# A change to a kernel

A Trainium2 kernel in raw Bass. Each change is traced through the code before it is run; then its result is given, and at the end why.

## The inputs

From the reference program:

~~~python
D_MODEL = 1024
BATCH = 1
SEQ = 512
DEPTH = 2
GRID_W = 64
CTX_LEN = 256
HEAD_DIM = 64
ROPE_THETA = 10000.0
Q_BLOCK = 128
RMS_EPS = 1e-6
H_A = 8
NOPE_A = 64
ROPE_A = 32
V_A = 64
Q_LORA = 384
KV_LORA = 256
H_B = 8
KV_B = 2
G_B = H_B // KV_B
AB_IN = Q_LORA + KV_LORA + ROPE_A + H_B * HEAD_DIM + 2 * KV_B * HEAD_DIM
AB_OUT = H_A * V_A + H_B * HEAD_DIM
H_C = 16
WIN_R = 8
WIN_C = 16
C_WIDTH = H_C * HEAD_DIM
N_GROUPS = 4
EXPERTS_PER_GROUP = 8
N_EXPERTS = N_GROUPS * EXPERTS_PER_GROUP
TOP_K = 2
D_EXPERT = 512
MOE_BLOCK = 128
N_EVEN = (DEPTH + 1) // 2
N_ODD = DEPTH // 2
RET_HEADS = 4
RET_HEAD_DIM = 128
RET_CHUNK = 128
DSA_HEADS = 8
DSA_HEAD_DIM = 64
DSA_PATTERNS = ((128, 1), (512, 4), (2048, 16))
DSA_BLOCK = 128
T5_BUCKETS = 32
T5_MAX_DIST = 2048
MLSTM_HEADS = 4
MLSTM_HEAD_DIM = 256
MLSTM_CHUNK = 128
MLSTM_CONV = 4
D_FF = 2816
FFN_CONV = 3
LN_EPS = 1e-5
DEEPNORM_ALPHA = (2.0 * DEPTH) ** 0.25
DEEPNORM_BETA = (8.0 * DEPTH) ** -0.25
N_ODD_2 = DEPTH // 2
def setup_inputs(seed=0):
    out = dict(first_inputs(seed))
    for name, value in second_inputs(seed + 1).items():
        if name != "x":
            out[name + "_2"] = value
    return out
def setup_inputs(seed=0):
    import zlib
    import numpy as np
    out = dict(_drawn_inputs(seed))
    spreads = {}
    factors = {'norm_mix': 2.919,
     'mla_q_norm': 5.634,
     'mla_kv_norm': 3.095,
     'gqa_q_norm': 6.619,
     'gqa_k_norm': 6.248,
     'na_rpb': 8.0,
     'moe_b_rg': 8.0,
     'moe_b_re': 4.073,
     'rel_bias_2': 6.45,
     'odd_conv_w_2': 5.348,
     'ffn_conv_b_2': 8.0}
    for name, (base, spread) in spreads.items():
        noise = np.random.default_rng([zlib.crc32(name.encode()), seed]).standard_normal(out[name].shape)
        drawn = base * np.exp(spread * noise) if base else spread * noise
        out[name] = __import__('jax').numpy.asarray(drawn.astype(out[name].dtype))
    for name, factor in factors.items():
        out[name] = (out[name] * factor).astype(out[name].dtype)
    return out
~~~

## The kernel

This version passes the check below. Parts that the changes do not touch are left out, as marked.

~~~python
import math
from contextlib import ExitStack
import numpy as np
import concourse.bass as bass
from concourse import mybir
F32 = mybir.dt.float32
F32R = mybir.dt.float32r
I32 = mybir.dt.int32
ACT = mybir.ActivationFunctionType
ALU = mybir.AluOpType
AX = mybir.AxisListType
PART = 128
BANK = 512
D = 1024
DC = D // PART
CTX, SEQ = 256, 512
TOK = CTX + SEQ
CTX_T, SEQ_T, TOK_T = CTX // PART, SEQ // PART, TOK // PART
# ... lines 19 to 24 left out
H_B, KV_B, HEAD = 8, 2, 64
# ... lines 26 to 31 left out
RET_H, RET_D = 4, 128
# ... lines 33 to 35 left out
ML_H, ML_D, ML_CONV = 4, 256, 4
# ... lines 37 to 46 left out
PARAM_BLOCKS = (
# ... lines 48 to 81 left out
def shape_constants():
    k = {}
    k["ident"] = np.eye(PART, dtype=np.float32)
# ... lines 85 to 143 left out
        self.slot, self.source, self.ring, self.after = slot, source, ring, after
class Ready:
    def __init__(self, ahead):
        self.ahead, self.ring, self.after = ahead, None, None
class Product:
    def __init__(self, operands, shape, take, load, engine, finish):
        self.operands, self.shape, self.take, self.load, self.engine, self.finish = operands, shape, take, load, engine, finish
class Ahead:
    def __init__(self, P, pieces, into=None):
# ... lines 153 to 161 left out
class FirstSlab:
    def __init__(self, nc, P, first, sb, sem):
        self.nc, self.P, self.first = nc, P, first
        self.hi, self.lo = (sb(f"first_{part}", [PART, DC, HALF_SLAB], F32R) for part in ("hi", "lo"))
        self.rounded, self.split = sem("first_rounded"), sem("first_split")
    def pool(self, pool):
        raw = raw_slab(self.P, 0)
        self.first.wait(pool)
        self.nc.gpsimd.tensor_copy(self.hi[:], raw).then_inc(self.rounded, 1)
        pool.wait_ge(self.rounded, 1)
        self.nc.gpsimd.tensor_tensor(self.lo[:], raw, self.hi[:].bitcast(F32), ALU.subtract).then_inc(self.split, 1)
# ... lines 173 to 178 left out
        self.eng, self.sem, self.n = eng, sem, 0
# ... lines 180 to 194 left out
    def sem(name):
        sems.append(nc.alloc_semaphore(f"{tag}_{name}"))
        return sems[-1]
    return sb, ps, sem
def load_stage(nc, A, K, P, ada):
    with ExitStack() as ctx:
        sb, ps, sem = scope(nc, ctx, "load")
        tokens = sb("tokens", [PART, TOK_T, D])
# ... lines 203 to 211 left out
        def _(sp):
            nonlocal n_const
            for name, tile in (("ident", P.ident), ("ones", P.ones), ("pick", P.pick)):
# ... lines 215 to 232 left out
        used = [sum(n for _, n in entries) for entries in PARAM_BLOCKS]
        n_turns = TOK_T * 2 + len(PARAM_BLOCKS)
        def take(n):
# ... lines 236 to 239 left out
            return P.cols[:, b * PART:b * PART + used[b]], turned[n % 4][:, 0, 0:used[b]]
# ... lines 241 to 265 left out
        def _(pe):
            pe.wait_ge(const_in, n_const)
            pe.wait_ge(tokens_in, 32)
            for n in range(n_turns):
                if n >= 4:
                    pe.wait_ge((act_done, dve_done)[n % 2], (n - 4) // 2 + 1)
                if n < TOK_T * 2:
                    t, half = n // 2, n % 2
                    for c in range(4):
                        at = (half * 4 + c) * PART
                        last = nc.tensor.transpose(turned[n % 4][:, c, :], tokens[:, t, at:at + PART], P.ident[:])
                else:
# ... lines 278 to 280 left out
                    last = nc.tensor.transpose(turned[n % 4][:, 0, 0:used[b]], rows[0:used[b], b, :],
                                               P.ident[0:used[b], 0:used[b]])
# ... lines 283 to 294 left out
class Conditioning:
    GROUP = 4 * BANK
    GROUPS = DEPTH * 6 * D // (4 * BANK)
    def __init__(self, nc, A, P):
        self.nc, self.A, self.P = nc, A, P
        self.used, self.copied, self.turned, self.biased, self.scaled = (
            nc.alloc_semaphore("ada_" + n) for n in ("used", "copied", "turned", "biased", "scaled"))
# ... lines 302 to 315 left out
    def fetch(self, sp, u):
        g, c = divmod(u, DC)
        l, part = divmod(g, 3)
        if self.reuses[u] is not None:
            sp.wait_ge(self.used, 4 * (self.reuses[u] + 1))
        sp.dma_start(self.slot[u], self.A["w_ada"][l, c * PART:(c + 1) * PART, part * self.GROUP:(part + 1) * self.GROUP]
                     ).then_inc(self.into[u], 16)
    def multiply(self, pe, u):
# ... lines 324 to 327 left out
        for q in range(4):
            self.nc.tensor.matmul(self.acc[g % 2][q * QUAD:(q + 1) * QUAD, :], self.P.cond[:, c, :],
                                  self.slot[u][:, q * BANK:(q + 1) * BANK], start=c == 0, stop=c == DC - 1).then_inc(self.used, 1)
    def copy(self, act, g):
        act.wait_ge(self.used, 4 * DC * (g + 1))
# ... lines 333 to 335 left out
    def turn(self, pe, g):
# ... lines 337 to 339 left out
        for j in range(4):
            last = self.nc.tensor.transpose(self.turned_ps[:, j, :], self.rows[:, j * PART:(j + 1) * PART], self.P.ident[:])
        last.then_inc(self.turned, 1)
    def bias(self, dve, g):
        l, part = divmod(g, 3)
        P, V, n = self.P, self.nc.vector, self.GROUP // PART
# ... lines 346 to 351 left out
        if part != 1:
# ... lines 353 to 355 left out
            V.scalar_tensor_tensor(P.scale[:, l, which, :, :], P.mod[:, l, sc * DC:(sc + 1) * DC, :], 1.0,
# ... lines 357 to 376 left out
        self.nc, self.P, self.ada, self.gained = nc, P, ada, sem
# ... lines 378 to 384 left out
        P = self.P
# ... lines 386 to 404 left out
def norm_stage(nc, P, tag, jobs, eps, center=False, ahead=None, beside=None, group=None, squares_in=None, slab=None):
    C, n_tok = DC, sum(j.n for j in jobs)
    with ExitStack() as ctx:
        sb, ps, sem = scope(nc, ctx, tag)
# ... lines 409 to 442 left out
        def _(act):
# ... lines 444 to 451 left out
            nc.scalar.activation(root[:], total[:, 0:n_tok // QUADS], ACT.Sqrt, scale=inv_n, bias=P.eps[:, eps:eps + 1]).then_inc(rooted, 1)
            if group is not None:
                group.scalar(act)
            for n, j in enumerate(jobs):
                if j.bias is not None:
                    for c, dst in enumerate(j.dst):
                        act.wait_ge(scaled, n * C + c + 1)
                        nc.scalar.activation(dst, dst, ACT.Identity, bias=j.bias[c]).then_inc(shifted, 1)
# ... lines 460 to 517 left out
    n_tok, RING = TOK, 3
    m = n_tok // QUADS
    with ExitStack() as ctx:
        sb, ps, sem = scope(nc, ctx, tag)
# ... lines 522 to 576 left out
def modulate_jobs(P, l, which, spans):
    return [NormJob(
# ... lines 579 to 581 left out
        gain=[P.scale[:, l, which, c, w:w + 1] for c in range(DC)],
        bias=[P.mod[:, l, 3 * which * DC + c, w:w + 1] for c in range(DC)],
        size=D,
# ... lines 585 to 591 left out
    def __init__(self, slab, operands, shape, take, engine=None, finish=None):
        self.slab, self.operands, self.shape, self.take, self.engine, self.finish = slab, operands, shape, take, engine, finish
def split_stage(nc, P, tag, x, slabs, products, first, engines=("act", "dve"), banks=8, beside=None, slab=None):
    n_x = x.shape[-1]
    with ExitStack() as ctx:
        sb, ps, sem = scope(nc, ctx, tag)
# ... lines 598 to 600 left out
        bank = [ps(f"bank{b}", [PART, BANK]) for b in range(banks)]
# ... lines 602 to 704 left out
def half_slabs(P, w, first=0):
# ... lines 706 to 711 left out
def feature_slab(nc, products, slab, dst, spans, scale=None, func=None):
    for j in range(HALF_SLAB // PART):
        for t in spans:
            out = dst(j)[:, t]
            products.append(SplitProduct(
                slab, lambda w, x, j=j, t=t: [(w[:, c, j * PART:(j + 1) * PART], x[:, c, t]) for c in range(DC)],
                (PART, t.stop - t.start), activated(nc, out, func) if func else copy_to(nc, out, scale), "act" if func else None))
# ... lines 719 to 723 left out
def product_stage(nc, P, tag, loads, products, engines=("act", "dve"), banks=8, ahead=None, beside=None):
    with ExitStack() as ctx:
        sb, ps, sem = scope(nc, ctx, tag)
        bank = [ps(f"bank{b}", [PART, BANK]) for b in range(banks)]
# ... lines 728 to 797 left out
def copy_to(nc, dst, scale=None):
    def take(engine, result, link):
        if engine == "act":
            return nc.scalar.activation(dst, result, ACT.Copy, scale=1.0 if scale is None else scale)
        if scale is None:
            return nc.vector.tensor_copy(dst, result)
        return nc.vector.tensor_scalar(dst, result, scale, None, ALU.mult)
# ... lines 805 to 832 left out
        sb, ps, sem = scope(nc, ctx, tag)
# ... lines 834 to 884 left out
def attention_stage(nc, P, tag, turns, ahead=None, tables=None, store=None, also=None, windows=None):
    PIECE = 4
    N = len(turns)
    most = max(t.keys for t in turns)
    banks = -(-most // BANK)
    RING = 1 + banks
    biased = turns[0].bias is not None
    pieces = [-(-2 * t.chunks // PIECE) for t in turns]
    before = [sum(pieces[:k]) for k in range(N + 1)]
    group = [sum(t.first for t in turns[:k + 1]) - 1 for k in range(N)]
# ... lines 895 to 898 left out
    with ExitStack() as ctx:
        sb, ps, sem = scope(nc, ctx, tag)
# ... lines 901 to 907 left out
        mixed = ps("mixed", [PART, BANK])
# ... lines 909 to 932 left out
        def _(pe):
# ... lines 934 to 945 left out
            def turn(k):
                C = turns[k].chunks
                for p in range(pieces[k]):
# ... lines 949 to 951 left out
                    for m in span(k, p):
# ... lines 953 to 955 left out
                        last = nc.tensor.transpose(turned[n % RING][:, m % PIECE, :], probs[s][:, c * PART:(c + 1) * PART], P.ident[:])
                    last.then_inc(turned_ready, 1)
            def mix(k):
                t = turns[k]
                pe.wait_ge(turned_taken, before[k + 1])
                if t.first and group[k]:
                    pe.wait_ge(mixed_taken, group[k])
                for c in range(t.chunks):
                    for s in range(2):
                        last = nc.tensor.matmul(mixed[s * HEAD:(s + 1) * HEAD, t.at * PART:(t.at + 1) * PART], t.v(s, c),
                                                probs_t[k % 2][:, s * t.chunks + c, :], start=c == 0, stop=c == t.chunks - 1)
                        if c == t.chunks - 1:
                            last.then_inc(mixed_ready, 1)
            score(0)
            for k in range(N):
                if k + 1 < N:
                    score(k + 1)
                turn(k)
                if k:
                    mix(k - 1)
            mix(N - 1)
        @block.scalar
        def _(act):
            def exponent(k, s):
# ... lines 980 to 984 left out
                nc.scalar.activation(raised[s][:, 0:t.keys], src[:, 0:t.keys], ACT.Exp, bias=top[:, s:s + 1], scale=-1.0 if biased else 1.0,
# ... lines 986 to 993 left out
            def take_mixed(k):
                if turns[k].out is not None:
                    act.wait_ge(mixed_ready, 2 * k + 2)
                    nc.scalar.activation(turns[k].out, mixed[:, 0:(turns[k].at + 1) * PART], ACT.Copy).then_inc(mixed_taken, 1)
            exponent(0, 0)
            exponent(0, 1)
            for k in range(N):
                take_piece(k, 0)
                if k + 1 < N:
# ... lines 1003 to 1008 left out
            take_mixed(N - 1)
        @block.vector
        def _(dve):
# ... lines 1012 to 1040 left out
            for k in range(N):
                if biased:
                    for s in range(2):
                        normalise(k, s)
                        if k + 1 < N:
                            find_top(k + 1, s)
                else:
                    normalise(k, 0)
                    normalise(k, 1)
                    if k + 1 < N:
# ... lines 1051 to 1154 left out
        P.o = P.h
# ... lines 1156 to 1168 left out
        sb, _, sem = scope(nc, ctx, "l0w")
        windows = WindowRows(nc, A, K, P, sb, sem)
        attention_stage(nc, P, "attn", turns, ahead, store=distances, also=lambda sp: clear_rows(P, sp), windows=windows)
def ab_out_slabs(P, w):
# ... lines 1173 to 1177 left out
    return [pieces(n) for n in range(D // HALF_SLAB)]
# ... lines 1179 to 1185 left out
    split_stage(nc, P, tag, o, slabs, products, first, engines=("dve",))
# ... lines 1187 to 1193 left out
    RING = 18
    OWN = 13
    def __init__(self, n_tok):
        last = N_EXPERTS - FIXED
# ... lines 1198 to 1237 left out
class ExpertWeights:
    def __init__(self, nc, A, P, l, plan, sb, sem):
        self.nc, self.A, self.l, self.plan = nc, A, l, plan
        self.raw = [sb(f"raw{n}", [PART, PIECE])[:] for n in range(plan.OWN - 1)]
        self.raw += [P.h[:].rearrange("p c n -> p (c n)")[:, n * PIECE:(n + 1) * PIECE] for n in range(3)]
        self.raw += [P.ahead[:].rearrange("p c n -> p (c n)")[:, n * PIECE:(n + 1) * PIECE] for n in range(2)]
        self.late = sb("late", [PART, PIECE])[:]
        self.raw.append(self.late)
        self.raw_in = [sem(f"raw_in{n}") for n in range(plan.RING)]
    def load(self, sp, slot, e, k, into):
# ... lines 1248 to 1252 left out
        sp.dma_start(self.raw[slot], source[:, part * PIECE:(part + 1) * PIECE]).then_inc(into, 16)
# ... lines 1254 to 1259 left out
    def piece(self, rank, k):
        return self.raw[self.plan.at[rank, k] % self.plan.RING]
# ... lines 1262 to 1267 left out
        self.earlier, self.count, self.slot = (sb(n, [PART, PART]) for n in ("earlier", "count", "slot"))
# ... lines 1269 to 1284 left out
def expert_stage(nc, A, K, P, l, first_tok, spans):
    n_tok = TOK - first_tok
    NT = n_tok // PART
    plan = ExpertPlan(n_tok)
    EXTRA, BLOCKS, MAIN, N = plan.extra, plan.blocks, plan.main, plan.count
    AHEAD, LAST = FIXED * PIECES, N_EXPERTS - FIXED
    PAIRS = -(-N // 2)
    LOGITS = RouteInputs.LOGITS
    tag = f"moe{l}"
    with ExitStack() as ctx:
        sb, _, sem = scope(nc, ctx, tag)
        weights = ExpertWeights(nc, A, P, l, plan, sb, sem)
        inputs = RouteInputs(A, K, l, plan, weights, sb, sem)
        raw = weights.raw
        slot_token = sb("slot_token", [PART, BLOCKS], I32)
        row_of = sb("row_of", [PART, NT, 2], I32)
        weight = sb("weight", [PART, NT, 2])
# ... lines 1302 to 1305 left out
        rows_in = [sb(f"rows_in{n}", [PART, D]) for n in range(2)]
# ... lines 1307 to 1316 left out
        def visits_of(m):
            return range(2 * m, min(2 * m + 2, N))
# ... lines 1319 to 1327 left out
        def route():
            with ExitStack() as ctx:
# ... lines 1330 to 1333 left out
                turned = [ps(f"turned{n}", [PART, D]) for n in range(2)]
# ... lines 1335 to 1345 left out
                before = sb("before", [PART, NT + 1, N_EXPERTS])
# ... lines 1347 to 1403 left out
                def _(pe):
# ... lines 1405 to 1411 left out
                    for h, taken in enumerate((logits_t_act, logits_t_dve)):
                        pe.wait_ge(taken, 1)
                        rows = slice(h * TURN, h * TURN + LOGITS)
                        for t in range(NT // 2):
                            last = nc.tensor.transpose(logits_ps[h][:, t, :], logits_t[rows, t * PART:(t + 1) * PART], P.ident[rows, rows])
                        last.then_inc(logits_ready, 1)
                    def row(t):
# ... lines 1419 to 1423 left out
                        for c in range(DC):
                            last = nc.tensor.transpose(turned[t % 2][:, c * PART:(c + 1) * PART], P.h[:, c, at:at + PART], P.ident[:])
# ... lines 1426 to 1482 left out
                def _(dve):
# ... lines 1484 to 1521 left out
                    link(V.reciprocal(weight[:, :, 0], share[:, 1, :]))
                    link(V.tensor_tensor(weight[:, :, 1], weight[:, :, 0], gap[:], ALU.mult))
# ... lines 1524 to 1600 left out
        def blocks_run():
            with ExitStack() as ctx:
# ... lines 1603 to 1612 left out
                used, feats_ready, feats_taken = sem("used"), sem("feats_ready"), sem("feats_taken")
                silu_ready, hidden_ready = sem("silu_ready"), sem("hidden_ready")
                columns_ready, columns_taken, result_copied = sem("columns_ready"), sem("columns_taken"), sem("result_copied")
                def turn_rows(n):
                    by_chunk = rows_in[n][:].rearrange("t (p c) -> t c p", c=DC)
                    for c in range(DC):
                        last = nc.tensor.transpose(feats_ps[:, c, :], by_chunk[:, c, :], P.ident[:])
                    return last
                def turn_hidden(n):
                    by_chunk = hidden[n][HIGH, :].rearrange("t (p c) -> t c p", c=EC)
                    for c in range(EC):
                        last = nc.tensor.transpose(columns_ps[:, c, :], by_chunk[:, c, :], P.ident[HIGH, HIGH])
                    return last
                QUARTER, FEW = D_EXPERT // 2, slice(0, SMALL)
                def turn_hidden_small(n):
                    by_chunk = hidden[n][HIGH, 0:QUARTER].rearrange("t (p c) -> t c p", c=EC)
                    for c in range(EC):
                        last = nc.tensor.transpose(columns_ps[LOW, c, :], by_chunk[:, c, :], P.ident[HIGH, HIGH])
                    return last
                def wide_half_small(n, x, gate, up, h):
                    for c in range(4 * h, 4 * h + 4):
                        for q, weight in enumerate((gate, gate, up, up)):
                            at = (c % 4) * D_EXPERT + q % 2 * QUARTER
                            last = nc.tensor.matmul(wide_ps[n][q * SMALL:(q + 1) * SMALL, 0:QUARTER], x[:, c, :], weight[:, at:at + QUARTER],
                                                    start=c == 0, stop=c == DC - 1)
                    return last
                def down_half_small(n, rows, j):
                    for c in range(2 * j, 2 * j + 2):
                        for q in range(4):
                            at = (c % 2) * D + q * QUARTER
                            last = nc.tensor.matmul(result_ps[n][q * SMALL:(q + 1) * SMALL, 0:QUARTER], columns[n][:, c, FEW], rows[:, at:at + QUARTER],
                                                    start=c == 0, stop=c == EC - 1)
                    return last
                def wide_half(n, x, gate, up, h):
                    for c in range(4 * h, 4 * h + 4):
                        at = slice((c % 4) * D_EXPERT, (c % 4 + 1) * D_EXPERT)
                        nc.tensor.matmul(wide_ps[n][LOW, :], x[:, c, :], gate[:, at], start=c == 0, stop=c == DC - 1)
                        last = nc.tensor.matmul(wide_ps[n][HIGH, :], x[:, c, :], up[:, at], start=c == 0, stop=c == DC - 1)
                    return last
                def down_half(n, rows, j):
                    for c in range(2 * j, 2 * j + 2):
                        at = (c % 2) * D
                        nc.tensor.matmul(result_ps[n][LOW, :], columns[n][:, c, :], rows[:, at:at + BANK], start=c == 0, stop=c == EC - 1)
                        last = nc.tensor.matmul(result_ps[n][HIGH, :], columns[n][:, c, :], rows[:, at + BANK:at + D], start=c == 0, stop=c == EC - 1)
                    return last
                def take_silu(n, cols=D_EXPERT):
                    return nc.scalar.activation(hidden[n][HIGH, 0:cols], wide_ps[n][LOW, 0:cols], ACT.Silu)
                def take_hidden(n, cols=D_EXPERT):
                    return nc.vector.tensor_tensor(hidden[n][HIGH, 0:cols], hidden[n][HIGH, 0:cols], wide_ps[n][HIGH, 0:cols], ALU.mult)
                def wide_cols(s):
                    return QUARTER if plan.visits[s].small else D_EXPERT
                def columns_until(s):
                    return sum(2 if v.small else 1 for v in plan.visits[:s + 1])
                x_weights, x_stored, x_done = sem("x_weights"), sem("x_stored"), sem("x_done")
                x_gathered = P.pool_sems[l][4]
                x_index, x_turned, x_act = sem("x_index"), sem("x_turned"), sem("x_act")
                x_wide, x_silu, x_hidden, x_result = sem("x_wide"), sem("x_silu"), sem("x_hidden"), sem("x_result")
                x_rows, index_seen = sem("x_rows"), sem("index_seen")
# ... lines 1671 to 1681 stand in the diff
                        eng.wait_ge(stored[n], 16 * len(range(n, N, 2)))
                @block.sync
                def _(sp):
                    e, loaded = None, None
                    for n in range(plan.RING - 1, len(plan.order)):
                        if plan.order[n][0] != loaded:
                            loaded = plan.order[n][0]
                            e = chosen_expert(loaded)
                        if n >= plan.RING:
                            sp.wait_ge(used, plan.freed[plan.order[n - plan.RING]])
                        weights.fetch(sp, n, e)
                    sp.wait_ge(used, 4 * N)
                    extras = nc.sync.value_load(n_extra[0:1, 0:1], min_val=0, max_val=EXTRA)
                    with sp.Fori(0, EXTRA) as i:
                        with sp.If(extras > i):
                            e = nc.sync.value_load(extra_expert[0:1, bass.ds(i, 1)], min_val=0, max_val=N_EXPERTS - 1)
                            for k in range(PIECES):
                                weights.load(sp, k, e, k, x_weights)
                            sp.wait_ge(x_act, i * 3 + 3)
                            rows = P.y_dram[bass.ds((i + MAIN) * SLOTS, SLOTS), :]
                            sp.dma_start(rows[:, 0:BANK], result[0][LOW, :]).then_inc(x_stored, 16)
                            sp.dma_start(rows[:, BANK:D], result[0][HIGH, :]).then_inc(x_stored, 16)
                            sp.wait_ge(x_stored, i * 32 + 32)
                            sp.sem_inc(x_done, 1)
                @block.gpsimd
                def _(pool):
# ... lines 1708 to 1711 left out
                            nc.gpsimd.indirect_dma_start(y_quarters, bass.IndirectOffsetOnAxis(ap=quarter_rows[:, at:at + 1], axis=0),
                                                         result[s % 2][:, 0:QUARTER], None,
                                                         bounds_check=4 * MAIN * SLOTS - 1, oob_is_err=False).then_inc(stored[s % 2], 16)
                        else:
                            nc.gpsimd.indirect_dma_start(y_halves, bass.IndirectOffsetOnAxis(ap=half_rows[:, at:at + 1], axis=0), result[s % 2][:], None,
                                                         bounds_check=2 * MAIN * SLOTS - 1, oob_is_err=False).then_inc(stored[s % 2], 16)
                    extras = nc.gpsimd.value_load(n_extra[0:1, 0:1], min_val=0, max_val=EXTRA)
                    for s in range(N):
                        m = s // 2 + 2
                        if s % 2 == 0 and m < PAIRS:
                            pool.wait_ge(feats_ready, m - 1)
                            gather_pair(m)
                        if s:
                            store(s - 1)
                    store(N - 1)
                    pool.wait_ge(feats_ready, PAIRS)
                    pool.sem_inc(x_done, 1)
                    with pool.Fori(0, EXTRA) as i:
                        with pool.If(extras > i):
                            nc.gpsimd.tensor_copy(token_now[:], slot_token[0:SLOTS, bass.ds(i + MAIN, 1)]).then_inc(x_index, 1)
                            pool.wait_ge(x_index, i + 1)
                            pool.sem_inc(index_seen, 1)
                            gather(rows_in[0][LOW, :], token_now[:], x_gathered)
                            pool.wait_ge(x_done, i + 2)
                            pool.sem_inc(index_seen, 1)
                    pool.wait_ge(used, 4 * N)
# ... lines 1738 to 1744 stand in the diff
                @block.tensor
                def _(pe):
                    def rows(m):
                        pe.wait_ge(gathered[m % 2], 16 * gathers_until(m))
                        if m:
                            pe.wait_ge(feats_taken, m)
                        turn_rows(m % 2).then_inc(feats_ready, 1)
                    def wide(s):
                        rank = plan.visits[s].rank
                        pe.wait_ge(feats_taken, s // 2 + 1)
                        if s >= 2:
                            pe.wait_ge(hidden_ready, s - 1)
                        for h in range(2):
                            for k in (2 * h, 2 * h + 1):
                                weights.wait(pe, rank, k)
                            (wide_half_small if plan.visits[s].small else wide_half)(s % 2, feats[s // 2 % 2][:, :, half(s)], weights.piece(rank, 2 * h), weights.piece(rank, 2 * h + 1), h).then_inc(used, 1)
                    def down(s):
                        rank = plan.visits[s].rank
                        pe.wait_ge(columns_taken, columns_until(s))
                        if s >= 2:
                            pe.wait_ge(result_copied, s - 1)
                        for j in range(2):
                            weights.wait(pe, rank, WIDE_PIECES + j)
                            (down_half_small if plan.visits[s].small else down_half)(s % 2, weights.piece(rank, WIDE_PIECES + j), j).then_inc(used, 1)
                    def hidden_rows(s):
                        pe.wait_ge(hidden_ready, s + 1)
                        if s:
                            pe.wait_ge(columns_taken, columns_until(s - 1))
                        (turn_hidden_small if plan.visits[s].small else turn_hidden)(s % 2).then_inc(columns_ready, 1)
                    extras = nc.tensor.value_load(n_extra[0:1, 0:1], min_val=0, max_val=EXTRA)
                    rows(0)
                    for s in range(N):
                        if s:
                            hidden_rows(s - 1)
                        wide(s)
                        if s % 2 and s + 1 < N:
                            rows(s // 2 + 1)
                        if s:
                            down(s - 1)
                    hidden_rows(N - 1)
                    down(N - 1)
                    with pe.Fori(0, EXTRA) as i:
                        with pe.If(extras > i):
                            pe.wait_ge(x_gathered, i * 16 + 16)
                            turn_rows(0).then_inc(x_turned, 1)
                            pe.wait_ge(x_weights, i * 96 + 96)
                            pe.wait_ge(x_act, i * 3 + 1)
                            for h in range(2):
                                last = wide_half(0, feats[0][:, :, LOW], raw[2 * h], raw[2 * h + 1], h)
                            last.then_inc(x_wide, 1)
                            pe.wait_ge(x_hidden, i + 1)
                            pe.sem_inc(turn_seen, 1)
                            turn_hidden(0).then_inc(x_rows, 1)
                            pe.wait_ge(x_act, i * 3 + 2)
                            for j in range(2):
# ... lines 1800 to 1811 stand in the diff
                        act.wait_ge(feats_ready, m + 1)
                        nc.scalar.activation(feats[m % 2][:], feats_ps[:], ACT.Copy).then_inc(feats_taken, 1)
                    def take_columns(s):
                        act.wait_ge(columns_ready, s + 1)
                        if plan.visits[s].small:
                            for part, rows in enumerate((LOW, HIGH)):
                                nc.scalar.activation(columns[s % 2][rows, :, FEW], columns_ps[LOW, :, part * SMALL:(part + 1) * SMALL],
                                                     ACT.Copy).then_inc(columns_taken, 1)
                        else:
                            nc.scalar.activation(columns[s % 2][:], columns_ps[:], ACT.Copy).then_inc(columns_taken, 1)
                    def gate(s):
                        act.wait_ge(used, plan.done["wide", s, 1])
                        take_silu(s % 2, wide_cols(s)).then_inc(silu_ready, 1)
                    def take_result(s):
                        act.wait_ge(used, plan.done["down", s, 1])
                        if s >= 2:
                            act.wait_ge(stored[s % 2], 16 * (s // 2))
                        cols = QUARTER if plan.visits[s].small else BANK
                        nc.scalar.activation(result[s % 2][:, 0:cols], result_ps[s % 2][:, 0:cols], ACT.Copy).then_inc(result_copied, 1)
                    extras = nc.scalar.value_load(n_extra[0:1, 0:1], min_val=0, max_val=EXTRA)
                    take_feats(0)
                    for s in range(N):
                        if s:
                            take_columns(s - 1)
                        gate(s)
                        if s % 2 and s + 1 < N:
                            take_feats(s // 2 + 1)
                        if s:
                            take_result(s - 1)
                    take_columns(N - 1)
                    take_result(N - 1)
                    all_stored(act)
                    with act.Fori(0, EXTRA) as i:
                        with act.If(extras > i):
                            act.wait_ge(x_turned, i + 1)
                            nc.scalar.activation(feats[0][:], feats_ps[:], ACT.Copy).then_inc(x_act, 1)
                            act.wait_ge(x_wide, i + 1)
                            take_silu(0).then_inc(x_silu, 1)
                            act.wait_ge(x_rows, i + 1)
# ... lines 1851 to 1861 stand in the diff
                    extras = nc.vector.value_load(n_extra[0:1, 0:1], min_val=0, max_val=EXTRA)
                    for s in range(N):
                        dve.wait_ge(silu_ready, s + 1)
                        take_hidden(s % 2, wide_cols(s)).then_inc(hidden_ready, 1)
                    with dve.Fori(0, EXTRA) as i:
# ... lines 1867 to 1886 stand in the diff
        blocks_run()
def clear_rows(P, sp):
    cols = P.zero.shape[-1]
    zero = P.zero[:].unsqueeze(1).to_broadcast([PART, D // cols, cols])
    for b in range(Y_ROWS // PART):
        sp.dma_start(P.y_dram[b * PART:(b + 1) * PART, :].rearrange("p (a b) -> p a b", b=cols), zero).then_inc(P.rows_cleared, 16)
CLEARED = 16 * (Y_ROWS // PART)
class WindowRows:
    LAST, PER = GRID_W - 1, 16
    def __init__(self, nc, A, K, P, sb, sem):
        self.nc, self.A, self.K, self.P = nc, A, K, P
        self.n_rows = H_C * REL_R // 2
        self.biases = sb("window_biases", [self.n_rows, 2, 2 * GRID_W - 1])
        self.outside = sb("window_outside", [self.n_rows, GRID_W, GRID_W])
        self.made = [sb(f"window_made{n}", [self.n_rows, self.PER, GRID_W]) for n in range(2)]
        self.cleared, self.ins, self.ready = sem("window_cleared"), sem("window_ins"), sem("window_ready")
        self.stored = [sem(f"window_stored{n}") for n in range(2)]
    def fetch(self, sp):
        sp.wait_ge(self.cleared, 1)
        at = self.LAST - REL_C // 2
        sp.dma_start(self.biases[:, :, at:at + REL_C], self.A["na_rpb"][0].rearrange("(n h) r c -> (h r) n c", n=2)).then_inc(self.ins, 16)
        sp.dma_start(self.outside[:].rearrange("p w c -> p (w c)"),
                     self.K["outside"][0:GRID_W, :].rearrange("w c -> (w c)").unsqueeze(0).to_broadcast([self.n_rows, GRID_W * GRID_W])).then_inc(self.ins, 16)
    def pool(self, pool):
        G = self.nc.gpsimd
        G.memset(self.biases[:], 0.0).then_inc(self.cleared, 1)
# ... lines 1913 to 1921 left out
        P, R = self.P, self.n_rows
# ... lines 1923 to 1930 left out
        self.P, self.table, self.table_in = P, table, [sem(f"table_in{i}") for i in range(H_C // 2)]
# ... lines 1932 to 1937 left out
def neighbourhood_mixer(nc, A, K, P, q, first, ahead, slab):
    with ExitStack() as ctx:
# ... lines 1940 to 1943 left out
        for n in range(3 * D // HALF_SLAB):
            part, at = divmod(n, D // HALF_SLAB)
# ... lines 1946 to 1955 left out
        sb, _, sem = scope(nc, ctx, "na_tab")
# ... lines 1957 to 1967 left out
def lat_norm_job(P, gain, bias):
    return [NormJob(n=SEQ, src=[P.x[:, c, LAT] for c in range(DC)], dst=[P.x[:, c, LAT] for c in range(DC)],
                            gain=[gain(c) for c in range(DC)], bias=None if bias is None else [bias(c) for c in range(DC)],
                    size=D)]
# ... lines 1972 to 1981 left out
        self.nc, self.A, self.K, self.P = nc, A, K, P
# ... lines 1983 to 2000 left out
        P = self.P
# ... lines 2002 to 2004 left out
class Retention:
# ... lines 2006 to 2008 left out
        self.nc, self.K, self.P, self.q, self.k, self.v, self.g, self.y, self.decay = nc, K, P, q, k, v, g, y, decay
# ... lines 2010 to 2015 left out
        self.bank = [ps(f"side{n}", [PART, BANK]) for n in range(2)]
# ... lines 2017 to 2081 left out
    def vector(self, dve, n):
        V, j = self.nc.vector, n - 3
# ... lines 2084 to 2124 left out
        if 0 <= h < RET_H and step == 0:
# ... lines 2126 to 2132 left out
            V.tensor_tensor(self.diagonal[:].rearrange("p (t n) -> p t n", n=PART), self.P.ident[:].unsqueeze(1).to_broadcast([PART, SEQ_T, PART]),
# ... lines 2134 to 2142 left out
    def scalar(self, act, n):
# ... lines 2144 to 2153 left out
        if 0 <= h < RET_H and step == 0:
# ... lines 2155 to 2157 left out
            self.nc.scalar.activation(self.root[:], self.norm[:, 0:SEQ_T], ACT.Sqrt, scale=1.0 / RET_D, bias=self.P.eps[:, 1:2]).then_inc(self.rooted, 1)
class DistanceTables:
    def __init__(self, P, sem, table):
        self.P, self.table = P, table
# ... lines 2162 to 2167 left out
def even_mixer(nc, A, K, P, first, ahead, slab):
    with ExitStack() as ctx:
# ... lines 2170 to 2177 left out
        for n in range(7 * PER):
# ... lines 2179 to 2181 left out
            else:
                d, j0, scale = {0: (qk, 0, None), 1: (qk, RET_H, RET_D ** -0.5), 3: (g, 0, None), 4: (qkd, 0, HEAD ** -0.5),
                                5: (qkd, DSA_H // 2, None)}[part]
                feature_slab(nc, products, n, lambda j, d=d, at=j0 + 2 * at: d[:, at + j, :], whole, scale, ACT.Silu if part == 3 else None)
        _, _, sem = scope(nc, ctx, "even_d")
# ... lines 2187 to 2205 left out
def convolved(nc, P, c, n_chunks, y):
    def tap(back):
        at = P.col["odd_conv_w_2"] + (ML_CONV - 1 - back) * n_chunks + c
        return P.cols[:, at:at + 1]
    def take(engine, result, link):
        ins = nc.vector.tensor_scalar(y, result, tap(0), None, ALU.mult)
        for back in range(1, ML_CONV):
            link(ins)
            ins = nc.vector.scalar_tensor_tensor(y[:, back:], result[:, 0:SEQ - back], tap(back), y[:, back:], ALU.mult, ALU.add)
        return ins
    return take
class MemoryGates:
    FIRST, LOGS, LATE, SPREAD = 17, 20, 22, 28
    def __init__(self, nc, A, K, ident, sb, ps, sem, rows, key_log, minus_top, floor):
        self.nc, self.A, self.K, self.ident = nc, A, K, ident
# ... lines 2221 to 2237 left out
        V, at = self.nc.vector, n - self.FIRST
# ... lines 2239 to 2286 left out
    def tensor(self, pe, n):
        T = self.nc.tensor
        if n == self.SPREAD:
            pe.wait_ge(self.ins, 48)
            pe.wait_ge(self.gates_ready, 1)
            for t in range(SEQ_T):
                last = T.transpose(self.turned[:, t, :], self.u[:, t * PART:(t + 1) * PART], self.ident[0:ML_H, 0:ML_H])
# ... lines 2294 to 2304 left out
def memory_stage(nc, K, P, q, k, v, gate_o, key_log, minus_top, floor, ahead):
    DCH = ML_D // PART
    with ExitStack() as ctx:
        sb, ps, sem = scope(nc, ctx, "mem")
# ... lines 2309 to 2319 left out
        N = ML_H * SEQ_T
# ... lines 2321 to 2325 left out
        def _(pe):
# ... lines 2327 to 2335 left out
            for n in range(N):
                h, b = divmod(n, SEQ_T)
                if n + 1 < N:
# ... lines 2339 to 2348 left out
        def _(act):
            for n in range(N):
# ... lines 2351 to 2359 left out
        def _(dve):
# ... lines 2361 to 2369 left out
            for n in range(N):
# ... lines 2371 to 2377 left out
                if n + 2 < N:
# ... lines 2379 to 2388 left out
def odd_mixer(nc, A, K, P, first, ahead, slab):
    with ExitStack() as ctx:
# ... lines 2391 to 2398 left out
        with ExitStack() as low:
            sb, ps, sem = scope(nc, low, "gates")
            rows = P.h[:].rearrange("p c n -> p (c n)")[0:ML_H].rearrange("p (k n) -> p k n", n=SEQ)
            gates = MemoryGates(nc, A, K, P.ident, sb, ps, sem, rows, key_log, minus_top, floor)
# ... lines 2403 to 2422 left out
def ffn_stage(nc, A, P, l, first, slab):
    tag = f"ffn{l}"
    PAIRS = FC // 2
    RING = 4
    with ExitStack() as ctx:
        sb, _, sem = scope(nc, ctx, tag)
        hidden = sb("hidden", [PART, FC, SEQ])
        down = [sb(f"down{s}", [PART, D]) for s in range(RING)]
        ends = sb("ends", [PART, 2, D])
# ... lines 2432 to 2434 left out
        with ExitStack() as up:
            sb, ps, sem = scope(nc, up, tag + "u")
            raw = P.ahead[:].rearrange("p (s n a) (b m) -> p s (n a b m)", s=2, n=2, m=PART)
            w_hi, w_lo = ([made, sb(f"w_{part}1", [PART, 2, DC, PART], F32R)] for part, made in zip(("hi", "lo"), slab.halves()))
            x_hi, x_lo = (sb(f"x_{part}", [PART, DC, SEQ], F32R) for part in ("hi", "lo"))
            mixed = [sb(f"mixed{s}", [PART, SEQ]) for s in range(2)]
# ... lines 2441 to 2484 left out
            def _(dve):
                V = nc.vector
                dve.sem_inc(hidden_ready, 2)
                def split(s, j, arrivals):
                    hi, lo = (w[s][:].rearrange("p n c m -> p (n c m)") for w in (w_hi, w_lo))
                    dve.wait_ge(slab_in[s], arrivals)
                    V.tensor_copy(hi, raw[:, s]).then_inc(w_rounded, 1)
                    dve.wait_ge(w_rounded, j + 1)
                    V.tensor_tensor(lo, raw[:, s], hi.bitcast(F32), ALU.subtract).then_inc(w_split, 1)
                def process(s, i):
# ... lines 2495 to 2498 left out
                    V.tensor_scalar(mixed[s][:], gate_ps[s][:], col(taps + (FFN_CONV - 1) * FC), col(shift), ALU.mult, ALU.add).then_inc(conv_step, 1)
                    for back in range(1, FFN_CONV):
                        dve.wait_ge(conv_step, i * 2 * FFN_CONV + s * FFN_CONV + back)
                        V.scalar_tensor_tensor(mixed[s][:, back:], gate_ps[s][:, 0:SEQ - back], col(taps + (FFN_CONV - 1 - back) * FC),
                                               mixed[s][:, back:], ALU.mult, ALU.add).then_inc(conv_step, 1)
                    dve.wait_ge(silu_ready, j + 1)
                    V.tensor_tensor(hidden[:, bass.ds(j, 1), :], mixed[s][:].unsqueeze(1), up_ps[s][:].unsqueeze(1), ALU.mult).then_inc(hidden_ready, 1)
# ... lines 2506 to 2520 left out
            def _(act):
                for c in range(DC):
                    nc.scalar.activation(x_hi[:, c, :], P.x[:, c, LAT], ACT.Copy).then_inc(x_rounded, 1)
                with act.Fori(0, PAIRS) as i:
                    for s in range(2):
                        act.wait_ge(conv_step, i * 2 * FFN_CONV + (s + 1) * FFN_CONV)
                        nc.scalar.activation(mixed[s][:], mixed[s][:], ACT.Silu).then_inc(silu_ready, 1)
        with ExitStack() as last:
# ... lines 2529 to 2531 left out
            w_hi, w_lo = ([sb(f"w_{part}{s}", [PART, D], F32R) for s in range(2)] for part in ("hi", "lo"))
# ... lines 2533 to 2579 left out
def store_stage(nc, P, out):
    with ExitStack() as ctx:
        sb, ps, sem = scope(nc, ctx, "store")
        rows = [sb(f"rows{n}", [PART, D]) for n in range(2)]
# ... lines 2584 to 2588 left out
        def _(pe):
            for t in range(SEQ_T):
# ... lines 2591 to 2593 left out
                for c in range(DC):
                    half, at = divmod(c * PART, BANK)
                    last = nc.tensor.transpose(turned[t % 2][half][:, at:at + PART], P.x[:, c, CTX + t * PART:CTX + (t + 1) * PART], P.ident[:])
# ... lines 2597 to 2622 left out
def build(nc, A, K, out):
    with ExitStack() as ctx:
        sb, _, _ = scope(nc, ctx, "all")
        P = Place(col=param_columns())
        P.x = sb("x", [PART, DC, TOK])
        P.h = sb("h", [PART, DC, TOK])
        P.cols = sb("cols", [PART, len(PARAM_BLOCKS) * PART])
        P.cond = sb("cond", [PART, DC, QUAD])
        P.mod = sb("mod", [PART, DEPTH, 6 * DC, 2])
        P.scale = sb("scale", [PART, DEPTH, 2, DC, 2])
        P.gq_gain = sb("gq_gain", [PART, 1])
        P.eps = sb("eps", [PART, 2])
        P.ident, P.ones = (sb(n, [PART, PART]) for n in ("ident", "ones"))
        P.pick = sb("pick", [PART, 2, PART])
        P.ahead = sb("ahead", [PART, DC, BANK])
        P.ahead_in, P.ahead_loads = nc.alloc_semaphore("ahead_in"), 0
        P.zero, P.rows_cleared = sb("zero", [PART, 128]), nc.alloc_semaphore("rows_cleared")
        P.h_dram = nc.dram_tensor("h_rows", [TOK, D], F32, kind="Internal").ap()
        P.t_dram = nc.dram_tensor("t_rows", [DSA_H, PART * (SEQ + PART)], F32, kind="Internal").ap()
        P.w_dram = nc.dram_tensor("w_rows", [GRID_W, H_C * REL_R, GRID_W], F32, kind="Internal").ap()
        P.t_stored = nc.alloc_semaphore("t_stored")
        P.y_dram = nc.dram_tensor("y_rows", [Y_ROWS, D], F32, kind="Internal").ap()
        P.pool_sems = [[nc.alloc_semaphore(f"pool{l}_{n}") for n in range(8)] for l in range(DEPTH)]
        both = [(slice(0, CTX), 1), (LAT, 0)]
# ... lines 2647 to 2682 left out
        P.o = P.h
# ... lines 2684 to 2706 left out
_OUT = ((1, SEQ, D), "float32")
# ... lines 2708 to 2721 left out
~~~

## The check

Each version is built for the chip and then run in the instruction-level simulator with its race detector on. The run must end, and the outputs must be finite and agree with the reference within bounds. A version can fail by a data race, a semaphore race, a deadlock, NaN or inf, wrong values, a read of memory that it has not written, or a refusal by the build. The simulator fills memory that was never written with NaN and refuses most reads of bytes that still belong to an earlier tile. The race detector takes semaphore waits and drains, with what follows from them, as order. Queue order serves between TensorE's matmuls and transposes, except in the row-tile case below; on another engine it does not order a compute instruction's write after an earlier compute instruction's read, whatever the distance. It also counts as data races, when nothing orders them, two engines on one PSUM bank and 32-partition quadrant, reads included; two matmuls from different row tiles of one tiling mode into one bank and quadrant; and two Pool instructions in which different Q7 cores both read or both write the same 16 partitions, the cores being counted from each operand's start partition. A wait on an engine's compute instruction covers its earlier compute instructions. Most reads of SBUF or PSUM bytes last written under another tensor's name are refused, padding included.

## Change 1, to the kernel above

~~~diff
--- before.py
+++ after.py
@@ -1671,11 +1671,12 @@
                 turn_seen = sem("turn_seen")
                 RING, HALF = 3, DC // 2
                 picked = [[raw[n][:, j * D:(j + 1) * D] for j in range(2)] for n in range(RING)]
-                mixed = [raw[RING][:, n * D:(n + 1) * D] for n in range(2)]
+                shares = raw[RING][:, 0:NT * 2 * PART].rearrange("p (t j n) -> p t j n", t=NT, j=2)
+                shares_made = sem("shares_made")
                 back = [[feats_ps[:, n * HALF:(n + 1) * HALF] for n in range(2)],
                         [p[:].rearrange("p (c n) -> p c n", n=PART) for p in wide_ps]]
                 picked_in = [P.pool_sems[l][5 + n] for n in range(RING)]
-                mix_halved, mix_ready, mix_turned, mix_added = sem("mix_halved"), sem("mix_ready"), sem("mix_turned"), sem("mix_added")
+                mix_turned, mix_added = sem("mix_turned"), sem("mix_added")
                 block = ctx.enter_context(nc.Block())
                 def all_stored(eng):
                     for n in range(2):
@@ -1738,7 +1739,7 @@
                     all_stored(pool)
                     for t in range(NT):
                         if t >= RING:
-                            pool.wait_ge(mix_ready, t - RING + 1)
+                            pool.wait_ge(mix_turned, 2 * (t - RING + 1))
                         for j in range(2):
                             nc.gpsimd.indirect_dma_start(picked[t % RING][j], None, P.y_dram[0:BLOCKS * SLOTS, :],
                                                          bass.IndirectOffsetOnAxis(ap=row_of[:, t, j:j + 1], axis=0)).then_inc(picked_in[t % RING], 16)
@@ -1800,12 +1801,16 @@
                                 last = down_half(0, raw[WIDE_PIECES + j], j)
                             last.then_inc(x_result, 1)
                     for t in range(NT):
-                        pe.wait_ge(mix_ready, t + 1)
-                        if t >= 2:
-                            pe.wait_ge(mix_added, (t - 1) * DC)
+                        pe.wait_ge(shares_made, 2 * NT)
+                        pe.wait_ge(picked_in[t % RING], 32 * (t // RING + 1))
                         for c in range(DC):
-                            last = nc.tensor.transpose(back[t % 2][c // HALF][:, c % HALF, :], mixed[t % 2][:, c * PART:(c + 1) * PART], P.ident[:])
-                        last.then_inc(mix_turned, 1)
+                            if t >= 2:
+                                pe.wait_ge(mix_added, (t - 2) * DC + c + 1)
+                            for j in range(2):
+                                last = nc.tensor.matmul(back[t % 2][c // HALF][:, c % HALF, :], picked[t % RING][j][:, c * PART:(c + 1) * PART],
+                                                        shares[:, t, j, :], start=j == 0, stop=j == 1)
+                            if c % HALF == HALF - 1:
+                                last.then_inc(mix_turned, 1)
                 @block.scalar
                 def _(act):
                     def take_feats(m):
@@ -1851,11 +1856,6 @@
                             nc.scalar.activation(columns[0][:], columns_ps[:], ACT.Copy).then_inc(x_act, 1)
                             act.wait_ge(x_result, i + 1)
                             nc.scalar.activation(result[0][:], result_ps[0][:], ACT.Copy).then_inc(x_act, 1)
-                    for t in range(NT):
-                        act.wait_ge(picked_in[t % RING], 32 * (t // RING + 1))
-                        if t >= 2:
-                            act.wait_ge(mix_turned, t - 1)
-                        nc.scalar.activation(mixed[t % 2], picked[t % RING][0], ACT.Identity, scale=weight[:, t, 0:1]).then_inc(mix_halved, 1)
                 @block.vector
                 def _(dve):
                     V = nc.vector
@@ -1867,20 +1867,17 @@
                         with dve.If(extras > i):
                             dve.wait_ge(x_silu, i + 1)
                             take_hidden(0).then_inc(x_hidden, 1)
-                    def mix(t):
-                        dve.wait_ge(mix_halved, t + 1)
-                        dve.wait_ge(picked_in[t % RING], 32 * (t // RING + 1))
-                        V.scalar_tensor_tensor(mixed[t % 2], picked[t % RING][1], weight[:, t, 1:2], mixed[t % 2],
-                                               ALU.mult, ALU.add).then_inc(mix_ready, 1)
-                    mix(0)
+                    dve.wait_ge(used, 4 * N)
                     for t in range(NT):
-                        if t + 1 < NT:
-                            mix(t + 1)
-                        dve.wait_ge(mix_turned, t + 1)
+                        for j in range(2):
+                            V.tensor_scalar(shares[:, t, j, :], P.ident[:], weight[:, t, j:j + 1], None, ALU.mult).then_inc(shares_made, 1)
+                    for t in range(NT):
                         at = first_tok + t * PART
                         w = int(at < CTX)
                         for c in range(DC):
                             x = P.x[:, c, at:at + PART]
+                            if c % HALF == 0:
+                                dve.wait_ge(mix_turned, 2 * t + c // HALF + 1)
                             V.scalar_tensor_tensor(x, back[t % 2][c // HALF][:, c % HALF, :], P.mod[:, l, 5 * DC + c, w:w + 1], x,
                                                    ALU.mult, ALU.add).then_inc(mix_added, 1)
         route()
~~~

### Trace

1. The hunks, in order.
 - Setup: `mixed` in `raw[3]` goes. `shares`, a [128, NT, 2, 128] view of `raw[RING]`, arrives with `shares_made`; `mix_halved` and `mix_ready` go.
 - Pool: the gather's slot-reuse wait becomes `mix_turned >= 2*(t-RING+1)`.
 - PE: transposes of `mixed` become pairs of matmuls of `picked` by `shares` into `back`. The `mix_added` wait moves inside the chunk loop, and `mix_turned` rises once per four chunks.
 - ACT: its mixing loop goes.
 - DVE: `mix` goes. `wait_ge(used, 4 * N)`, 2·NT writes of `shares`, and a half-tile wait on `mix_turned` come in.

2. Size and values of `shares`. `wide_half` indexes a piece up to 4·512 = 2048 columns, and `picked` cuts it into two of D = 1024. With `first_tok` 0, NT = 6 and the view takes 1536 columns; with 256, NT = 4 and it takes 1024. Both fit. Each slice is `P.ident` times `weight[:, t, j:j+1]`, a diagonal of that tile's weights. `tensor_scalar` takes a [P, 1] fp32 pointer scalar and SBUF operands, which is legal. No new SBUF is allocated.

3. Are the bytes of `raw[3]` free when DVE writes them? In the main run the readers are matmuls that raise `used`: two in `wide` and two in `down` per visit, so `used >= 4N` covers them all, and PE waited for each weight load through `weights.wait`. In the extra loop `sp` loads pieces 0 to 5 (96 = 6·16 counts) and `wide_half` reads `raw[0..3]`. DVE passes `x_silu >= i+1`, which follows ACT's `x_wide >= i+1`, which follows the last reader of `raw[3]`. Pieces 4 and 5, read later, lie elsewhere. Ordered either way; the tensor name is unchanged too.

4. Does the product equal the old mix? `matmul` gives `lhsT.T @ rhs`. `picked[..][:, c*128:(c+1)*128]` is [token, feature], `shares[:, t, j, :]` is [token, token]. The result is [feature, token], with each token column scaled by its weight, and j = 0 and 1 summed. That is the transpose of the weighted sum. Operands start at partition 0 with K = 128 and M = 128; output is 128 fp32 columns inside one bank. Legal and correct in layout.

5. Can `start=j == 0` damage another chunk in the bank? The Trainium skill's PSUM page says that the first matmul of a group clears the bank's written bits but not its data. Chunk c's pair is issued consecutively and is complete as a group before chunk c+1 starts, so c+1's clear removes only bits that no one needs again. Sums are right.

6. Gather data and slot reuse. Pool raises `picked_in[t % 3]` by 32 per tile; PE waits 32 for t = 0, 1, 2, and 64 for t = 3, 4, 5. Pool at t = 3 waits `mix_turned >= 2`, which is both halves of t = 0; at t = 5 it waits 6, both halves of t = 2. The increments sit on each half's last matmul and cover the earlier ones. The slots are safe.

7. First use of the banks. `back[0]` is `feats_ps` (two banks) and `back[1]` is the two `wide_ps` tiles. ACT's last main read of `feats_ps` is covered by PE's `feats_taken` waits in `wide`; in extras `x_act >= i*3+1` covers it. Reads of `wide_ps` by ACT's silu and DVE's `take_hidden` precede DVE's `shares` writes, directly or through `silu_ready` and `x_silu`. PE waits `shares_made >= 2*NT`. So tiles 0 and 1 enter free banks.

8. DVE's reads against PE's writes within a tile. At t = 0, c = 0, DVE waits `mix_turned >= 1`, raised by chunk 3, so the whole first bank is written. At c = 4 it waits for 2, the second bank. For t = 1 it waits for 3 and 4. No write of the same tile meets a read in the same bank.

9. Does PE's reuse two tiles later keep the same rule? The lines are
 `if t >= 2:`
 `pe.wait_ge(mix_added, (t - 2) * DC + c + 1)`.
 With DC = 8, at t = 2, c = 0 the wait is for 1. DVE's first addition, the read of tile 0 chunk 0, is then done. PE writes `back[0][0][:, 0, :]`, chunk 0 of the first bank of `feats_ps`. DVE's second, third and fourth additions read `back[0][0][:, 1..3, :]`: the same 2 KiB bank and all four quadrants, in other columns. They come after the increment waited for, and that count says nothing about them.

10. Could another wait order them? At t = 2 PE also waits `shares_made >= 2*NT`, raised before any addition, and `picked_in[2] >= 32`, raised by a gather without a reuse wait, since t < RING. Neither comes after DVE's additions of tile 0. In the other direction, DVE's read of tile 0 chunk 1 precedes only later DVE increments, and PE does not wait for those before the write. DVE's waits on `mix_turned` order PE's earlier writes of tile 0 before the reads, not the reads before tile 2's writes.

11. Does the difference in columns save it? The Trainium skill's PSUM page says that access by two engines to one bank and quadrant collides at disjoint columns too, and that PSUM must be guarded by bank. The check also counts the pair. PE may well be busy with tile 1 while DVE finishes tile 0, but that is timing, not an order. The removed line waited for `(t - 1) * DC`, which is 8 at t = 2 and covered every read of tile 0.

12. The same gap elsewhere: t = 2, c = 1 waits for 2 with chunks 2 and 3 unread by any order; c = 4 waits for 5 with chunks 5 to 7 open. Tile 3 does it in `wide_ps`: c = 0 waits for 9, leaving tile 1's chunks 1 to 3. With NT = 6 the last tile, t = 5, c = 0, waits for 25 and leaves tile 3's chunks 1 to 3. Both layers reach t = 2, as NT is at least 4.

13. Liveness and removed waits. At t = 2 PE needs `mix_added` 1 to 8, which DVE raises after tile 0's halves; DVE's tile 2 then needs counts 5 and 6. Pool needs counts that PE raises from Pool's earlier gathers, already issued. No cycle. ACT's removed loop takes `mix_halved` with it, and no printed waiter remains on it or on `mix_ready`. Each new semaphore is raised only by compute instructions of one engine, so no ambiguous count appears.

14. Forecast. The arithmetic, the `shares` storage, the gather reuse and the liveness close. What stays open is PE's chunk-wise wait against DVE's reads of the rest of the bank, first at t = 2, c = 0. It is unordered whatever the timing, so a race report on a PSUM bank is expected.

Verdict before the run: it fails with a data race (chance of passing: 6 in 100).

### Result

The version failed with a data race.

~~~text
PsumBankConflict: PSUM bank conflict (core 0): PE WRITE(moe0b_feats_ps) and the earlier DVE READ(moe0b_feats_ps) both use PSUM bank 0, partitions 0-31, and nothing orders them: the earlier instruction is DVE instruction #660 and engine PE is only synchronized with DVE instructions through #657.
Prior Instruction I-10098 : DVE TensorScalarPtr out=[dt.float32@all_x_set+2304:[[6144, 128], [1, 128]]] in=[dt.float32@moe0b_feats_ps_set+384:[[1024, 128], [1, 128]], dt.float32@all_mod_set+87:[[192, 128], [1, 1]], dt.float32@all_x_set+2304:[[6144, 128], [1, 128]]] op0=AluOpType.mult reverse0=False op1=AluOpType.add reverse1=False apply_transpose=False is_tensor_scalar_addr=False is_scalar_tensor_tensor=True is_tensor_tensor_scan=False negate_second_output=False  update:S[moe0b_mix_added]++1
Current Instruction I-9498 :  PE Matmult wait:S[moe0b_mix_added]>=1 out=[dt.float32@moe0b_feats_ps_set:[[1024, 128], [1, 128]]] in=[dt.float32@moe0_raw3_set+512:[[2048, 128], [1, 128]], dt.float32@moe0_raw2_set:[[2048, 128], [1, 128]]] start_tensor_calc=True stop_tensor_calc=False tile_size=(128, 128) tile_position=(0, 0) 
~~~

## Trying a fix

Step 9 found it. PE's wait for `mix_added` 1 covers DVE #657, chunk 0. Chunk 3's read, #660 at `feats_ps` offset 384, stays open in PSUM bank 0. The wait must cover all four reads of each half, including the places in step 12.

~~~diff
--- before.py
+++ after.py
@@ -1805,6 +1805,6 @@
                         pe.wait_ge(picked_in[t % RING], 32 * (t // RING + 1))
                         for c in range(DC):
-                            if t >= 2:
-                                pe.wait_ge(mix_added, (t - 2) * DC + c + 1)
+                            if t >= 2 and c % HALF == 0:
+                                pe.wait_ge(mix_added, (t - 2) * DC + c + HALF)
                             for j in range(2):
                                 last = nc.tensor.matmul(back[t % 2][c // HALF][:, c % HALF, :], picked[t % RING][j][:, c * PART:(c + 1) * PART],
~~~

At t = 2 PE waits for 4 before the first bank and 8 before the second; at t = 5 for 28 and 32. Each count covers the four reads that the bank still owed. DVE reaches those counts from tile t - 2 alone, so no cycle arises. The remaining risk is a second fault hidden by the first, in left-out storage or semaphore use; the printed lines show none. Chance of passing: 91 in 100.

The patched version passed the check.

The run confirms that no race, deadlock or wrong value remains in the simulator; the patched version was not run on a chip. The patch cures the fault. It gives up only the wait per chunk: PE may not refill a bank while DVE still reads its later chunks, but it may refill one half while DVE reads the other. The one edit also mends c = 4 and the later tiles, `wide_ps` included.

## Why change 1 failed

The rule that decides the case comes from the check and from the Trainium skill's PSUM page: two engines on one bank and quadrant collide even at disjoint columns, so some wait must order DVE's reads of that bank and quadrant before PE's first new write there. Before the change, the wait for `(t - 1) * DC` did so for both banks of the tile.

A chip is exposed too: the page measures error 1004 and wrong reads when the accesses overlap. Whether they overlap in time in this kernel was not run.

The trace in hindsight. The forecast was right. Steps 9 and 10 decided it, and they hold: one excludes the count itself as cover for the rest of the bank, the other excludes the remaining waits. Recounted, the places in step 12 are right as well: 9 at t = 3 and 25 at t = 5, each leaving three chunks of the bank open. The passing run of the patched version settles for the simulator the doubts on `shares` in `raw[3]`, slot reuse on `mix_turned`, and liveness; the lines for the first two are unchanged there, and the new, higher counts on `mix_added` did not deadlock. Step 3 leaned on `weights.wait`, whose body is left out.

To carry over. When a wait that guarded a whole PSUM tile is split into finer counts, check that each count, or another wait, covers every earlier access by another engine to the bank and quadrants about to be written, not just to the columns being replaced.
